# A change to a kernel

A Trainium2 kernel in Tile. Each change is traced through the code before it is run; then its result is given, and at the end why.

## The inputs

From the reference program:

~~~python
D_MODEL = 2048
BATCH = 1
SEQ = 512
DEPTH = 2
D_MIX = D_MODEL
HEAD_DIM = 128
N_HEADS_A = 8
N_HEADS_B = 8
D_A = N_HEADS_A * HEAD_DIM
D_B = N_HEADS_B * HEAD_DIM
IDX_HEADS = 16
IDX_DIM = 64
TOPK_MAX = 256
Q_BLOCK = 128
RET_CHUNK = 128
N_BUCKETS = 32
MAX_EXACT = 16
MAX_DISTANCE = 128
ROPE_BASE = 10000.0
EPS = 1e-6
IN_SIZES = (D_A, HEAD_DIM, HEAD_DIM, D_A, IDX_HEADS * IDX_DIM, IDX_DIM, IDX_HEADS, D_B, D_B, D_B, D_B)
N_IN = 2 * D_A + 2 * HEAD_DIM + IDX_HEADS * IDX_DIM + IDX_DIM + IDX_HEADS + 4 * D_B
kernel_name = "hymba_dsa_retnet_hybrid"
_drawn_inputs = setup_inputs
def setup_inputs(seed: int = 0) -> dict:
    key = jax.random.key(seed)
    ks = jax.random.split(key, 12)
    f32 = jnp.float32
    x = jax.random.normal(ks[0], (BATCH, SEQ, D_MODEL), f32)
    c = jax.random.normal(ks[1], (BATCH, D_MODEL), f32)
    positions = jnp.broadcast_to(jnp.arange(SEQ, dtype=jnp.int32)[None, :], (BATCH, SEQ))
    rel_bias = 0.5 * jax.random.normal(ks[2], (N_BUCKETS, N_HEADS_A), f32)
    norm_gain = 1.0 + 0.05 * jax.random.normal(ks[3], (DEPTH, D_MODEL), f32)
    w_mod = 0.5 * D_MODEL ** -0.5 * jax.random.normal(ks[4], (DEPTH, D_MODEL, 3 * D_MODEL), f32)
    b_mod = 0.02 * jax.random.normal(ks[5], (DEPTH, 3 * D_MODEL), f32)
    w_in = D_MODEL ** -0.5 * jax.random.normal(ks[6], (DEPTH, D_MODEL, N_IN), f32)
    q_norm_gain = 1.0 + 0.05 * jax.random.normal(ks[7], (DEPTH, HEAD_DIM), f32)
    k_norm_gain = 1.0 + 0.05 * jax.random.normal(ks[8], (DEPTH, HEAD_DIM), f32)
    ret_norm_gain = 1.0 + 0.05 * jax.random.normal(ks[9], (DEPTH, D_B), f32)
    w_out = D_MIX ** -0.5 * jax.random.normal(ks[10], (DEPTH, D_MIX, D_MODEL), f32)
    return {"x": x, "c": c, "positions": positions, "rel_bias": rel_bias,
            "norm_gain": norm_gain, "w_mod": w_mod, "b_mod": b_mod, "w_in": w_in,
            "q_norm_gain": q_norm_gain, "k_norm_gain": k_norm_gain,
            "ret_norm_gain": ret_norm_gain, "w_out": w_out}
def setup_inputs(seed=0):
    import zlib
    import numpy as np
    out = dict(_drawn_inputs(seed))
    spreads = {}
    factors = {'rel_bias': 3.762,
     'norm_gain': 2.748,
     'b_mod': 2.718,
     'q_norm_gain': 8.0,
     'k_norm_gain': 8.0,
     'ret_norm_gain': 5.435}
    for name, (base, spread) in spreads.items():
        noise = np.random.default_rng([zlib.crc32(name.encode()), seed]).standard_normal(out[name].shape)
        drawn = base * np.exp(spread * noise) if base else spread * noise
        out[name] = __import__('jax').numpy.asarray(drawn.astype(out[name].dtype))
    for name, factor in factors.items():
        out[name] = (out[name] * factor).astype(out[name].dtype)
    return out
~~~

## The kernel

This version passes the check below. Parts that the changes do not touch are left out, as marked.

~~~python
import math
from collections import deque
from contextlib import ExitStack
import numpy as np
import concourse.bass as bass
import concourse.tile as tile
from concourse import mybir
from concourse._compat import with_exitstack
F32 = mybir.dt.float32
F32R = mybir.dt.float32r
BF = mybir.dt.bfloat16
I32 = mybir.dt.int32
AF = mybir.ActivationFunctionType
OP = mybir.AluOpType
PSUM = bass.MemoryType.PSUM
DRAM = bass.MemoryType.DRAM
AX = mybir.AxisListType
P = 128
T = 512
NB = T // P
D = 2048
KT = D // P
DEPTH = 2
HA = 8
HB = 8
N_IN = 7504
QA, KA, VA, GA, QI, KI, WI, QB, KB, VB, GB = (
    0, 1024, 1152, 1280, 2304, 3328, 3392, 3408, 4432, 5456, 6480)
EPS = 1e-6
NEG = -1e30
REPL = -3e38
TOPK = 128
QT0 = TOPK
GBUFS = 28
BUD = 4.0
MWBUFS = 2
MODN = [{"QA": 0.5, "GA": 1.0, "GB": 1.5, "OUT": 1.65}, {"QA": 1.0, "GA": 1.0}]
DEBUG = False
PLAN = [("S", 0, 0), ("E", 4, 0, 2, 2, 0, 0), ("E", 5, 0, 2, 2, 0, 0), ("S", 0, 1), ("E", 4, 0, 2, 2, 0, 1), ("E", 5, 0, 2, 2, 0, 1),
# ... lines 40 to 46 left out
NE = 8
EARLY = [max(it[3] for it in PLAN if it[0] == "E" and it[1] == i) for i in range(NE)]
RMOD = 4.0
RBIAS, KBIAS = 7.0, 7
REST = [(0, 2, k) for k in range(16)] + [(1, q, k) for k in range(16) for q in (0, 1)] + [(1, 2, k) for k in range(16)]
HVA = 0
M0AHEAD = 4
MX0 = 2
KS = ((0, 1, 2, 3, 8, 9, 12, 13), (4, 5, 6, 7, 10, 11, 14, 15))
WA = 24
AT = {7: [("head", 0, 4), ("head", 4, 8), ("warm", 48)]}
AT_H = 8
AFTER = (0, 2, 1)
WB = 60
WK = 4
NEU = 0
EG = (1, 2, 3, 4, 5, 6, 12, 13)
SUMS = (7, 15)
LOADS = [("x", 0, 8), ("m", 0, 2), ("x", 8, 16), ("m", 0, 4), ("c", 0, 1), ("m", 0, 8), ("c", 1, 3)]
RATE = 390.0
T0, M1 = 28.8, 23.0
CLOCKS = {"SP": 27.0, "ACT": T0 + 1.2, "DVE": T0 + 1.5, "PE": T0}
WB0 = 4
WB1 = 16
WB2 = 14
C_ID, C_C, C_CAUS, C_INV, C_THR, C_BLK, C_ONE, C_END = 0, 128, 144, 272, 273, 274, 278, 406
C_BM, C_NG, C_RG, C_QG, C_KG, C_RB, C_RS, C_TOP, C_ALL = 406, 502, 534, 550, 552, 554, 562, 570, 571
def shape_constants():
# ... lines 75 to 78 left out
    half = 64
# ... lines 80 to 84 left out
    cst[:, C_THR] = np.tile((np.array(thr, np.float64) - 0.5).astype(np.float32), 4)
# ... lines 86 to 95 left out
def laid_out(host):
    cst, dec = shape_constants()
    prm = np.zeros((P, C_ALL - C_END), np.float32)
    def put(c0, rows):
        prm[:, c0 - C_END:c0 - C_END + rows.shape[0]] = rows.T
# ... lines 101 to 107 left out
    put(C_RB, np.tile(rel, (4, 1)).T)
    put(C_RS, np.tile(np.concatenate([np.zeros_like(rel[:1]), rel[:31]]), (4, 1)).T)
    put(C_TOP, np.tile(rel[31], 16)[None])
    seq = [(0, q, k) for k in range(KT) for q in (0, 1)] + REST
# ... lines 112 to 117 left out
class Group:
    def __init__(self, W, cols, kper, kind, nt, act, evac, pool="pj", pre=None, post=None, name="", kr=(0, KT), t0=0):
        self.t0 = t0
        self.W, self.cols, self.kper, self.kind, self.nt = W, cols, kper, kind, nt
        self.act, self.evac, self.pool, self.pre, self.post, self.name = act, evac, pool, pre, post, name
        self.N = sum(w for _, w in cols)
        self.k0, self.k1 = kr
        self.nch = (self.k1 - self.k0) // kper
        self.ps = None
class Product:
    def __init__(self, W, parts, form, act, done, pre=None, name="PROD"):
        self.W, self.parts, self.form, self.act = W, parts, form, act
        self.done, self.pre, self.name = done, pre, name
        self.post, self.nch = None, 2
@with_exitstack
def hybrid_trunk(ctx, tc, xt, positions, wmod, w_in, w_out, w_out1, cst_d, dec_d, out):
    nc = tc.nc
    arena = ctx.enter_context(tc.tile_pool(name="arena", bufs=1))
    ring = ctx.enter_context(tc.tile_pool(name="ring", bufs=3))
    gen = ctx.enter_context(tc.tile_pool(name="gen", bufs=GBUFS))
    small = ctx.enter_context(tc.tile_pool(name="small", bufs=1))
    psum = ctx.enter_context(tc.tile_pool(name="psum", bufs=4, space=PSUM))
    dram = ctx.enter_context(tc.tile_pool(name="dram", bufs=1, space=DRAM))
    ctx.enter_context(tc.manual_schedule(engines={mybir.EngineType.Pool}))
    mm = nc.tensor.matmul
    act = nc.scalar.activation
    stt = nc.vector.scalar_tensor_tensor
    tt = nc.vector.tensor_tensor
    ts = nc.vector.tensor_scalar
    dma = nc.sync.dma_start
    adma = nc.scalar.dma_start
    def G(name, dt=F32):
        return gen.tile([P, T], dt, name=name, tag="g")
    def MW(dt=F32):
        return gen.tile([P, D], dt, name="mw", tag="mw", bufs=MWBUFS)
    def PX(name):
        return psum.tile([P, T], F32, name=name, tag="px")
    def A(i, name, dt=F32):
        return arena.tile([P, T], dt, name=name, tag=f"A{i}")
    def sm(name, n, tag=None, bufs=1, dt=F32):
        return small.tile([P, n], dt, name=name, tag=tag or name, bufs=bufs)
    def f(a):
        return a.bitcast(F32)
    def transposed(o, i, idn):
        nc.tensor.transpose(o, i, idn)
    cst = sm("cst", C_ALL)
    posi = gen.tile([P, T], I32, name="posi", tag="g")
# ... lines 165 to 167 left out
    ident = cst[:, C_ID:C_ID + P]
    caus = cst[:, C_CAUS:C_CAUS + P]
    ones = cst[:, C_ONE:C_ONE + P]
    eps = sm("eps", 1)
# ... lines 172 to 175 left out
    xs_d = [xt.rearrange("(k p) t -> k p t", p=P), dram.tile([KT, P, T], F32, name="xs1")]
    bias_d = dram.tile([NB, P, HA, T], F32, name="bias_d")
# ... lines 178 to 180 left out
    def bm(l, o, n):
        return cst[:, C_BM + 3 * KT * l + o:C_BM + 3 * KT * l + o + n]
    def ng(l, o, n):
        return cst[:, C_NG + KT * l + o:C_NG + KT * l + o + n]
    MD = [sm(f"md{l}", 3 * KT) for l in range(DEPTH)]
    MB = [sm(f"mb{l}", 3 * KT) for l in range(DEPTH)]
    for l in range(DEPTH):
# ... lines 188 to 190 left out
        nc.vector.tensor_copy(MB[l][:, 2 * KT:], bm(l, 2 * KT, KT))
    def mod_col(l, q, k):
        n = 2 * k + q if q < 2 else 2 * KT + k
        return MD[l][:, n:n + 1]
    tasks = deque()
    flags = set()
    def spawn(g):
        tasks.append(g)
    def fill(budget):
        spent = 0.0
        for g in list(tasks):
            if spent >= budget:
                break
            while True:
                r = next(g, None)
                if r is None:
                    tasks.remove(g)
                    break
                cost, again = r
                spent += cost
                if not again or spent >= budget:
                    break
    def need(flag):
        n = 0
        while flag not in flags:
            n += 1
            assert n < 10000 and tasks, flag
            fill(1e9)
        if n:
            print("drained for", flag, n)
    stream = []
    wf, whl = {}, {}
    st = {"dma": 0, "hi": 0, "split": 0, "i": 0, "mod": 0.0}
    form = {}
    def block(g, ch, part):
        s, c0 = part
        return g.W[c0 // 256, 2 * s + ch].rearrange("p (k n) -> p k n", n=256)
    def load_product(i):
        g, ch = stream[i]
        parts = list(g.parts)
        if g.form == "plain":
            wf[i] = ring.tile([P, 1024], F32, name="wf", tag="wf")
# ... lines 233 to 246 left out
    def load_chunk(i):
        g, ch = stream[i]
        if isinstance(g, Product):
            return load_product(i)
        t = G("wf") if i in EG else ring.tile([P, 1024], F32, name="wf", tag="wf")
        v = t[:, :g.kper * g.N].rearrange("p (k n) -> p k n", n=g.N)
        o = 0
        for c0, w in g.cols:
            src = g.W[(g.k0 + ch * g.kper) * P:(g.k0 + (ch + 1) * g.kper) * P, c0:c0 + w]
            dma(v[:, :, o:o + w], src.rearrange("(k p) n -> p k n", p=P))
            o += w
        wf[i] = t
    extra = {}
    def split_hi(i):
        g, ch = stream[i]
        for t, c in extra.pop(i, ()):
            tt(wf[i][:, c], wf[i][:, c], t, op=OP.add)
        n, slot = (1024, i % 4) if isinstance(g, Product) else (g.kper * g.N, 0)
        h = form["x"][:, :1024] if slot == 3 else G("wh", F32R) if i in EG else ring.tile([P, 1024], F32R, name="wh", tag="wh")
        act(h[:, :n], wf[i][:, :n], AF.Copy)
        whl[i] = h
    def split_lo(i):
        g, ch = stream[i]
        n, slot = (1024, i % 4) if isinstance(g, Product) else (g.kper * g.N, 0)
        lo = form["x"][:, 1024:] if slot == 3 else G("wl", F32R) if i in EG else ring.tile([P, 1024], F32R, name="wl", tag="wl")
        tt(lo[:, :n], wf.pop(i)[:, :n], f(whl[i][:, :n]), op=OP.subtract)
        whl[i] = (whl[i], lo)
    def ahead(nd, ns, nh=0):
        while st["dma"] < min(nd, len(stream)):
            load_chunk(st["dma"])
            st["dma"] += 1
        while st["hi"] < min(max(ns, nh), len(stream)):
            split_hi(st["hi"])
            st["hi"] += 1
            if st["split"] < ns:
                split_lo(st["split"])
                st["split"] += 1
        while st["split"] < min(ns, len(stream)):
            split_lo(st["split"])
            st["split"] += 1
    def step(budget=3.0, modn=2):
        i = st["i"]
        st["i"] += 1
        g, ch = stream[i]
        first, last = ch == 0, ch == g.nch - 1
        ahead(i + 5 + isinstance(g, Product), i + 3 + isinstance(g, Product))
        if g.pre:
            g.pre(ch)
        st["mod"] += modn
        state["gate"] = f(whl[max(whl)][1][:, :1])
        while st["mod"] >= 1.0:
            st["mod"] -= 1.0
            next(modgen, None)
        if not last:
            fill(budget)
        chunk_mm(i)
        if g.post:
            g.post(ch)
        if last:
            fill(budget)
            if DEBUG:
                print(i, g.name, [t.__name__ for t in tasks])
    def product_mm(i):
        g, ch = stream[i]
        wh, wl = whl.pop(i)
        if ch == 0:
            g.ps = [psum.tile([P, T], F32, name=f"pj{n}", tag=t) for n, t in enumerate(("pj", "px"))]
        for n in range(2):
            q = g.ps[n][:, :256]
            for kk in range(4):
                ah, al = g.act(4 * ch + kk)
                o = 256 * kk + n * P
                s0, s1 = ch == 0 and kk == 0, ch == 1 and kk == 3
                mm(q, wh[:, o:o + P], ah, start=s0, stop=False)
                mm(q, wl[:, o:o + P], ah, start=False, stop=False)
                mm(q, wh[:, o:o + P], al, start=False, stop=s1)
        if ch == 1:
            g.done([q[:, :256] for q in g.ps])
    def chunk_mm(i, only=None, late=None):
        g, ch = stream[i]
        if isinstance(g, Product):
            return product_mm(i)
        if g.ps is None:
            g.ps = [psum.tile([P, T], F32, name=f"pj{n}", tag=g.pool) for n in range(g.nt)]
        end = only is None or only == g.kper - 1
        last = end and ch == g.nch - 1
        wh, wl = whl.pop(i) if end else whl[i]
        def low(n, k, o, s1):
            ah, al = g.act(k)
            if g.kind == "t":
                mm(g.ps[n][:, g.t0:], wh[:, o + n * P:o + (n + 1) * P], al[:, g.t0:], start=False, stop=s1)
            else:
                mm(g.ps[n][:, :g.N], al[:, n * P:(n + 1) * P], wh[:, o:o + g.N], start=False, stop=s1)
        def high(n, k, o, s0):
            ah, al = g.act(k)
            if g.kind == "t":
                q, o = g.ps[n][:, g.t0:], o + n * P
                mm(q, wh[:, o:o + P], ah[:, g.t0:], start=s0, stop=False)
                mm(q, wl[:, o:o + P], ah[:, g.t0:], start=False, stop=False)
            else:
                q = g.ps[n][:, :g.N]
                mm(q, ah[:, n * P:(n + 1) * P], wh[:, o:o + g.N], start=s0, stop=False)
                mm(q, ah[:, n * P:(n + 1) * P], wl[:, o:o + g.N], start=False, stop=False)
        ks = [(g.k0 + ch * g.kper + kk, kk * g.N) for kk in (range(g.kper) if only is None else (only,))]
        if only is not None:
            for n in range(g.nt):
                high(n, *ks[0], ks[0][0] == g.k0)
        for n in range(g.nt):
            for k, o in ks:
                if only is None:
                    high(n, k, o, k == g.k0)
                low(n, k, o, k == g.k1 - 1)
            if last:
                if late is None:
                    g.evac(n, g.ps[n])
                else:
                    late.append((g.evac, n, g.ps[n]))
        if last:
            g.ps = None
    def mod_add(l, q, k, w, lo=0, hi=D):
        init = mpart["t"] if lo else 0.0
        a = mod_col(l, q, k)
        if hi < D:
            a = mpart["t"] = sm("mp", 1, bufs=4)
        if "gate" in state:
            nc.gpsimd.tensor_copy(a, state["gate"])
        nc.vector.tensor_tensor_reduce(w[:, lo:hi], w[:, lo:hi], cb[:, lo:hi], scale=ng(l, k, 1) if q == 1 else 1.0,
                                       scalar=init, op0=OP.mult, op1=OP.add, accum_out=a)
    def mod_end(l, a, n):
        tt(MD[l][:, a:a + n], MD[l][:, a:a + n], MB[l][:, a:a + n], op=OP.add)
# ... lines 377 to 380 left out
    def mod0_loads(lim=None):
        while m0["load"] < len(steps0):
# ... lines 383 to 387 left out
            if lo == 0:
# ... lines 389 to 396 left out
                else:
                    m0_tile[b] = arena.tile([P, D], F32, name="mw0", tag=f"HP{k[1]}")
# ... lines 399 to 401 left out
    def mod0_add():
        n = m0["add"]
        mod0_loads(n + 1)
        b, lo, hi = steps0[n]
        mod_add(0, b % 2, b // 2, m0_tile[b], lo, hi)
        end = b % 2 == 1 and hi == D
        if end:
            mod_end(0, b - 1, 2)
        m0["add"] += 1
        return b // 2, end
    def mod_rest():
        tiles = {}
        def load(j, lo):
            if j < len(REST):
                if lo == 0:
                    tiles[j] = MW()
                dma(tiles[j][:, lo:lo + D // 2], wmod[2 * KT + j][:, lo:lo + D // 2])
# ... lines 419 to 430 left out
    Hh, Hl = {}, {}
    HP = {}
    def HLT(k, name):
        if k % 2 == 0:
            HP[k // 2] = arena.tile([P, 4 * T], F32R, name=name, tag=f"HP{k // 2}")
        o = 2 * T * (k % 2)
        t = HP[k // 2][:, o:o + 2 * T]
        return t[:, :T], t[:, T:]
    def make_h(l, k, xt, rstd):
        u = G("u")
        hh, hl = HLT(k, "h")
        for c, r in zip(HALF, rstd) if isinstance(rstd, list) else [(slice(0, T), rstd)]:
            stt(u[:, c], xt[:, c], mod_col(l, 1, k), r, op0=OP.mult, op1=OP.mult)
            act(hh[:, c], u[:, c], AF.Identity, bias=mod_col(l, 0, k))
        for c in HALF if isinstance(rstd, list) else [slice(0, T)]:
            stt(hl[:, c], u[:, c], mod_col(l, 0, k), f(hh[:, c]), op0=OP.add, op1=OP.subtract)
        Hh[k], Hl[k] = hh, hl
    def put_y(k, yt, n=T):
        hh, hl = HLT(k, "y")
        act(hh[:, :n], yt[:, :n], AF.Copy)
        tt(hl[:, :n], yt[:, :n], f(hh[:, :n]), op=OP.subtract)
        Hh[k], Hl[k] = hh, hl
    def hact(k):
        return Hh[k], Hl[k]
    def add_sq(ssq, xt, k):
        if k == 0:
            act(ssq, xt, AF.Square)
        else:
            q = G("sq")
            act(q, xt, AF.Square)
            tt(ssq, ssq, q, op=OP.add)
    wz = sm("wz", P, dt=BF)
    nc.vector.memset(wz, 0.0)
    def warm(n, on=None, ps=None):
        if n:
            ps = PX("pw") if ps is None else ps
            if on is not None:
                mm(ps[:, P:P + 1], ones, on, start=True, stop=True)
            for _ in range(n):
                mm(ps[:, :P], wz, wz, start=True, stop=True)
    HALF = (slice(0, T // 2), slice(T // 2, T))
    def rstd_col(pss, n, tag="px", fill=0):
        r = sm("rcol", NB)
        nc.vector.tensor_reduce(r, pss[:, :n].rearrange("p (k j) -> p j k", j=NB), axis=AX.X, op=OP.add)
        act(r, r, AF.Sqrt, bias=eps, scale=1.0 / D)
        nc.vector.reciprocal(r, r)
        if fill:
            fill()
        state["prb"] = []
        for c in HALF:
            pb = psum.tile([P, T], F32, name="prb", tag=tag)[:, c]
            for j in range(2):
                n = c.start // P + j
                mm(pb[:, j * P:(j + 1) * P], r[:, n:n + 1].to_broadcast([P, P]), ident, start=True, stop=True)
            state["prb"].append(pb)
    def copy_rstd():
        state["rstd"] = G("rstd")
        for c, pb in zip(HALF, state.pop("prb")):
            act(state["rstd"][:, c], pb, AF.Copy)
    X = {}
    state = {}
    def load_x(k):
        X[k] = A(k, "xT")
        dma(X[k], xs_d[0][k])
    def row_sums(ps, q, col):
        for j in range(NB):
            mm(ps[:, col + j:col + j + 1], q[:, j * P:(j + 1) * P], ones[:, :1], start=True, stop=True)
        return col + NB
    def bcast_c(i):
        ps = PX("pc")
        for j in range(4):
            n = 4 * i + j
            mm(ps[:, j * P:(j + 1) * P], cs[:, n:n + 1].to_broadcast([P, P]), ident, start=True, stop=True)
        return ps
    def make_xr(k):
        if "prb" in state:
            for c, pb in zip(HALF, state["prb"]):
                tt(X[k][:, c], X[k][:, c], pb, op=OP.mult)
        else:
            tt(X[k], X[k], state["rstd"], op=OP.mult)
    def make_hh(k):
        hh, hl = HLT(k, "h")
        act(hh, X[k], AF.Identity, bias=mod_col(0, 0, k), scale=mod_col(0, 1, k))
        Hh[k], Hl[k] = hh, hl
    def make_hv(k):
        act(X[k], X[k], AF.Identity, bias=mod_col(0, 0, k), scale=mod_col(0, 1, k))
    def make_hl(k):
        tt(Hl[k], X[k], f(Hh[k]), op=OP.subtract)
    def start():
        rot, bias = rot_tables(), bias_tables()
# ... lines 521 to 529 left out
        pss = psum.tile([P, T], F32, name="prs", tag="pj")
        warm(WA, ps=pss[:, P:])
# ... lines 532 to 536 left out
        warm(WB, ps=pss[:, P:])
        def cbs(i):
            v = cb[:, i * T:(i + 1) * T]
            if i % 2:
                nc.vector.tensor_copy(v, pc[i])
            else:
                act(v, pc[i], AF.Copy)
        pk = psum.tile([P, T], F32, name="pk", tag="pj")
        def head(lo, hi):
            for k in range(lo, hi):
                mm(pk[:, :2 * P], cs[:, k:k + 1].to_broadcast([P, P]), m0_tile[k // 8][:, k % 8 * 2 * P:(k % 8 + 1) * 2 * P],
                   start=k == 0, stop=k == KT - 1)
# ... lines 549 to 568 left out
        rstd_col(pss, col, tag="pj", fill=lambda: head(AT_H, KT))
# ... lines 570 to 572 left out
        warm(WK, ps=pss[:, P:])
# ... lines 574 to 587 left out
        return rot, bias
    def early_groups(rot, bias):
        ops, free = [], dict(CLOCKS)
        def op(eng, dur, urg, emit, deps=(), lat=0.12):
            o = {"e": eng, "d": dur, "u": urg, "f": emit, "p": [d for d in deps if d], "l": lat, "end": None}
            ops.append(o)
            return o
        def at(t):
            return {"end": t, "l": 0.0}
        first_k, first_c = {}, {}
        for n, (i, only, ks, _) in enumerate(WORK):
# ... lines 599 to 601 left out
        ms, hh, hl = {}, {}, {}
# ... lines 603 to 683 left out
        for ev, n, ps in final:
            ev(n, ps)
        pos_tables()
        act(onesr, ones, AF.Copy)
        flags.add("pos")
        next(bias)
        for l in range(DEPTH):
            ts(gqk[l], cst[:, C_QG + l:C_QG + l + 1], cst[:, C_KG + l:C_KG + l + 1], P ** -0.5, op0=OP.mult, op1=OP.mult)
        X.clear()
        st.update(i=NS, dma=NS, hi=NS, split=NS)
        while stores:
            stores.popleft()()
        spawn(rot)
        spawn(bias)
    groups = []
    def pre_l1(ch):
        if ch == 0:
            warm(WB2)
            make_h(1, 0, X[0], state["prb"])
            make_h(1, 1, X[1], state["prb"])
            copy_rstd()
        if ch < 7:
            for k in (2 * ch + 2, 2 * ch + 3):
                make_h(1, k, X[k], state["rstd"])
        if ch == 7:
            X.clear()
    tab = {}
    stores = deque()
    def rot_tables():
        pos = tab["pos"]
        ang, n, r = G("ang"), G("nn"), G("rr")
        ts(ang, pos, cst[:, C_INV:C_INV + 1], None, op0=OP.mult)
        magic = 12582912.0
        ts(n, ang, 1.0 / (2 * math.pi), magic, op0=OP.mult, op1=OP.add)
        ts(n, n, magic, None, op0=OP.subtract)
        c1 = 6.28125
        c2 = float(np.float32(2 * math.pi - c1))
# ... lines 721 to 735 left out
        tt(r, r, n, op=OP.add)
# ... lines 737 to 768 left out
    UNITS = [(j, q) for j in reversed(range(NB)) for q in range(8)]
    def indicators(j, q, dve=False, room=None):
        w = P * (j + 1)
        ind = []
        for i in range(2):
            t = room[:, 2 * T * i:2 * T * i + 2 * T] if room is not None else gen.tile([P, 2 * T], BF, name="ind", tag="g")
# ... lines 775 to 783 left out
    def unit_mm(j, q, ind, dve=False):
        w = P * (j + 1)
        ps = PX("pb")
        for i in range(3):
            for tau in (3, 2, 1, 0):
                mm(ps[32 * tau:32 * tau + 32, :w], tab["parts"][dve][i], ind[tau],
                   start=i == 0, stop=i == 2, tile_position=(0, 32 * tau))
        return j, q, ps
    def unit_end(j, q, ps):
        w = P * (j + 1)
        bt = G("bt")
        act(bt[:, :w], ps[:, :w], AF.Identity, bias=tab["top"])
        def store():
            dma(bias_d[j].rearrange("(q r) h s -> q (r h) s", q=8)[q][:, :w], bt[:, :w])
        stores.append(store)
    def bias_tables():
        yield 0.0, False
        left = UNITS[NEU:]
        while left:
            pair, left = left[:2 - len(left) % 2], left[2 - len(left) % 2:]
            room = gen.tile([P, 2 * D], BF, name="mw", tag="mw", bufs=MWBUFS)
# ... lines 805 to 816 left out
    def layer(l):
        W_in, W_out = w_in[l], (w_out, w_out1)[l]
        first = l == 0
        L = {}
        def evac_s(j, ps):
            if j == 0:
                L["VH"], L["VL"] = G("vah", F32R), G("val", F32R)
# ... lines 824 to 868 left out
        SAB = {}
        def evac_qi(base):
            def ev(n, ps):
                nt = base + n
                sa = A(2 * nt, "sa", F32R)
                sb = A(2 * nt + 1, "sb", F32R)
                c = slice(QT0, T)
                act(sa[0:64, c], ps[0:64, c], AF.Copy)
                act(sb[64:128, c], ps[64:128, c], AF.Copy)
                tt(sa[64:128, c], ps[0:64, c], f(sa[0:64, c]), op=OP.subtract)
                tt(sb[0:64, c], ps[64:128, c], f(sb[64:128, c]), op=OP.subtract)
                SAB[nt] = (sa, sb)
                spawn(idx_task(nt))
            return ev
        done_idx = []
        def idx_task(nt):
            while ("ki", l) not in flags:
                yield 0.0, False
# ... lines 887 to 906 left out
        def topk_task():
            L["mask"] = {0: caus}
            for j in range(1, NB):
                w = P * (j + 1)
                a = L["acc"][j]
                m8 = sm("m8", 8, bufs=2)
                for r in range(TOPK // 8):
                    nc.vector.max(m8, a[:, :w])
                    nc.vector.match_replace(a[:, :w], m8, a[:, :w], REPL)
                    yield 2 * (w + 66) / 960, True
                ts(a[:, :w], a[:, :w], -2e38, NEG, op0=OP.is_ge, op1=OP.mult)
                L["mask"][j] = a
            flags.add(("mask", l))
            yield 0.3, False
        vc = {}
        def evac_vb(half):
            def ev(j, ps):
                m = sm("vm", 4, bufs=2)
                v4 = ps.rearrange("p (h e) -> p h e", e=P)
                nc.vector.tensor_reduce(m, v4, axis=AX.X, op=OP.add)
                ts(m, m, 1.0 / P, None, op0=OP.mult)
                t = G("vc")
                tt(t.rearrange("p (h e) -> p h e", e=P), v4,
                   m.unsqueeze(2).to_broadcast([P, 4, P]), op=OP.subtract)
                vc[half, j] = t
            return ev
        def evac_qk(g):
            got = {}
            def ev(n, ps):
                if n == 0 and first:
                    need("rot")
                if n == 0 and g == 0:
                    need(("idx", l))
                b = A(2 * n, "rb_")
                t = A(8 + 2 * g + n, "ra_") if 2 * g + n < 8 else G("ra_")
                act(b[0:64], ps[64:128], AF.Copy)
                act(b[64:128], ps[0:64], AF.Copy)
                tt(t, ps, tab["cos"], op=OP.mult)
                got[n] = (b, t)
                if n == 3:
                    spawn(rot_task(g, got))
            return ev
        def rot_task(g, got):
            hl = {}
            for n in (0, 2, 1, 3):
# ... lines 952 to 959 left out
                if n == 2:
                    spawn(ret_task(2 * g, hl[0], hl[2]))
                if n == 3:
                    spawn(ret_task(2 * g + 1, hl[1], hl[3]))
                yield 1.8, n in (0, 1)
        def ret_task(h, q, k):
            (qh, ql), (kh, kl) = q, k
            while h > 0 and ("sc", l, h - 1) not in flags:
                yield 0.0, False
            dk, dk2 = G("dec"), G("dec2")
            dma(dk, dec_d[h][:, :T])
            dma(dk2, dec_d[h][:, T:])
            vh, vl = G("vh", F32R), G("vl", F32R)
            o = (h % 4) * P
            for j in range(NB):
                v = vc[h // 4, j][:, o:o + P]
                act(vh[:, j * P:(j + 1) * P], v, AF.Copy)
                tt(vl[:, j * P:(j + 1) * P], v, f(vh[:, j * P:(j + 1) * P]), op=OP.subtract)
            yield 0.8, True
            S = {}
            def scores(ps, o, j, c0):
                n = T - c0
                kb = slice(j * P, (j + 1) * P)
                dst = ps[:, o:o + n]
                mm(dst, kh[:, kb], qh[:, c0:], start=True, stop=False)
                mm(dst, kh[:, kb], ql[:, c0:], start=False, stop=False)
                mm(dst, kl[:, kb], qh[:, c0:], start=False, stop=True)
            def split(ps, d, width):
                s, sh, sl = G("s"), G("sh", F32R), G("sl", F32R)
                tt(s[:, :width], ps[:, :width], d[:, :width], op=OP.mult)
                act(sh[:, :width], s[:, :width], AF.Copy)
                tt(sl[:, :width], s[:, :width], f(sh[:, :width]), op=OP.subtract)
                return sh, sl
            ps = PX("psc")
            scores(ps, 0, 0, 0)
            a = split(ps, dk, T)
# ... lines 996 to 1036 left out
        Y = {}
        def evac_qa(g):
            got = {}
            def ev(j, ps):
                if j == 0:
                    need(("sc", l, HB - 1))
                    got["ss"] = sm("ssq4", 4 * NB, bufs=2)
                q = got[j] = G("qtok")
                act(q, ps, AF.Copy)
                scr = G("qsq")
                for n in range(4):
                    act(scr[:, :P], ps[:, n * P:(n + 1) * P], AF.Square,
                        accum_out=got["ss"][:, 4 * j + n:4 * j + n + 1])
                if j == NB - 1:
                    spawn(rq_task(g, got))
# ... lines 1052 to 1089 left out
            def logits(ps, o, j):
                w = max(P * (j + 1), 256)
                qb = slice(j * P, (j + 1) * P)
                dst = ps[:, o:o + w]
                mm(dst, qh[:, qb], L["KH"][:, :w], start=True, stop=False)
                mm(dst, qh[:, qb], L["KL"][:, :w], start=False, stop=False)
                mm(dst, ql[:, qb], L["KH"][:, :w], start=False, stop=True)
            def soft(j, ps, o):
                t, bo = bt[j]
                w = P * (j + 1)
                v = t[:, bo:bo + w]
                mx, su = sm("mx", 1, bufs=6), sm("su", 1, bufs=6)
                tt(v, ps[:, o:o + w], v, op=OP.add)
                nc.vector.tensor_tensor_reduce(v, v, L["mask"][j][:, :w], scale=1.0, scalar=-3e38,
                                               op0=OP.add, op1=OP.max, accum_out=mx)
                ts(mx, mx, -1.0, None, op0=OP.mult)
                act(v, v, AF.Exp, bias=mx, accum_out=su)
                nc.vector.reciprocal(su, su)
                Lt[j] = (v, su)
# ... lines 1109 to 1129 left out
        def value_task(h):
            V = [prob.pop(h), prob.pop(h + 1)]
            PT = {}
            def turned(*parts):
                ps = PX("ptr")
                hi, lo = G("pth", F32R), G("ptl", F32R)
                o = 0
                for k, qs in parts:
                    PT[k, qs[0] // 2] = (hi, lo, o, qs)
                    for j in qs:
                        for v in V:
                            transposed(ps[:, o:o + P], v[j][0][:, k * P:(k + 1) * P], ident)
                            o += P
                act(hi, ps, AF.Copy)
                tt(lo, ps, f(hi), op=OP.subtract)
            def values(half):
                ps = PX("patt")
                keys = [k for k in range(NB) if (k, half) in PT]
# ... lines 1148 to 1172 left out
        def evac_g(base):
            def ev(n, ps):
                k = base + n
                need(("att", l, k) if k < 8 else ("ret", l, k - 8))
                s = G("silu")
                act(s, ps, AF.Silu)
                tt(Y[k], Y[k], s, op=OP.mult)
            return ev
        def post_last(ch):
            for k in (2 * ch, 2 * ch + 1) if ch < 6 else (12, 13, 14, 15) if ch == 7 else ():
                if first:
                    put_y(k, Y.pop(k))
                else:
                    put_y(k, Y[k], 256 if k in KS[0] else T)
            if not first and ch >= 2:
                for m in (1, 3, 2):
                    form_t(m, ch - 2)
        Q = 256
        TF = {}
# ... lines 1192 to 1213 left out
        def strassen(g):
# ... lines 1215 to 1217 left out
            def plain(s, c):
                return lambda k: (Hh[KS[s][k]][:, c], Hl[KS[s][k]][:, c])
            def tform(m):
                return lambda k: TF[m, k]
            def xin(ch):
                if ch == 0:
                    for n in range(4):
                        t = r[n] = A(KS[0][4 * (g % 2) + n], "xr") if g else G("xr")
                        dma(t, xs_d[l][4 * g + n])
                    if g == 0:
                        L["ng"] = sm("ng", KT)
                        ts(L["ng"], MD[l][:, 2 * KT:], -1.0, None, op0=OP.mult)
            def gate(n, c, v, q):
                stt(r[n][:, c], v, q[:, 4 * g + n:4 * g + n + 1], r[n][:, c], op0=OP.mult, op1=OP.add)
            pos = MD[l][:, 2 * KT:]
            put = dma if g == 3 else nc.gpsimd.dma_start
            def d1(q):
                for i in range(2):
                    a = r["a", i] = G("pa")[:, :Q]
                    act(a, q[i], AF.Copy)
                    gate(i, lo, q[i], pos)
            def d2(q):
                for i in range(2):
                    gate(i, lo, q[i], pos)
            def d5(q):
                r["q5"] = q
            def d6(q):
                for i in range(2):
                    a = r["a", i]
                    tt(a, a, q[i], op=OP.subtract)
                    c = r["c", i] = G("pc")[:, :Q]
                    tt(c, r["q5"][i], a, op=OP.add)
            def d7(q):
                for i in range(2):
                    gate(2 + i, lo, q[i], L["ng"])
                    gate(2 + i, hi, q[i], L["ng"])
            def d3(q):
                for i in range(2):
                    gate(i, hi, q[i], pos)
                    put(out[(4 * g + i) * P:(4 * g + i + 1) * P, :], r[i])
            def d4(q):
                for i in range(2):
                    gate(2 + i, hi, r["c", i], L["ng"])
                    gate(2 + i, lo, r["a", i], L["ng"])
                    gate(i, hi, r["c", i], pos)
                    gate(2 + i, lo, q[i], L["ng"])
                    put(out[(4 * g + 2 + i) * P:(4 * g + 3 + i) * P, :], r[2 + i])
            at = {0: [(1, 6), (1, 7)], 1: [(3, 6), (3, 7)], 2: [(2, 6), (2, 7)],
                  4: [(4, 0)], 5: [(4, 1), (4, 2)], 6: [(4, 3)], 7: [(4, 4), (4, 5)], 8: [(4, 6)], 9: [(4, 7)]}
            def pre(n):
                def p(ch):
                    if n == 0:
                        xin(ch)
                    if g == 0:
                        for v in at.get(2 * n + ch, ()):
                            form_t(*v)
                return p
            seq = [([(0, N1)], "plain", plain(0, lo), d1),
# ... lines 1276 to 1280 left out
                   ([(1, N1)], "more", plain(1, hi), d3)]
            return [Product(W_out, *v, pre=pre(n)) for n, v in enumerate(seq)]
        xr = {}
        ss = {}
        def pre_out(g):
            def pre(ch):
                if ch == 0:
                    for n in range(4):
                        t = G("xr")
                        dma(t, xs_d[l][4 * g + n])
                        xr[4 * g + n] = t
            return pre
        def evac_out(g):
            def ev(n, ps):
                k = 4 * g + n
                t = A(k, "xn") if first else G("xo")
                stt(t, ps, mod_col(l, 2, k), xr.pop(k), op0=OP.mult, op1=OP.add)
                if first:
                    X[k] = t
                    if k == 0:
                        ss["t"] = G("ssq")
                    if k < KT - 2:
                        add_sq(ss["t"], t, k)
                        if k == KT - 5:
                            act(sm("dummy", 1), ss["t"][:, :1], AF.Sqrt)
                    else:
                        q = G("sq")
                        act(q, t, AF.Square)
                        if k == KT - 2:
                            ss["q"] = q
                        else:
                            pss = PX("prs")
                            row_sums(pss, ss.pop("t"), 0)
                            row_sums(pss, ss.pop("q"), NB)
                            warm(WB0)
                            row_sums(pss, q, 2 * NB)
                            warm(WB1, q[:, :1])
                            rstd_col(pss, 3 * NB)
                    dma(xs_d[1][k], t)
                else:
                    dma(out[k * P:(k + 1) * P, :], t)
            return ev
        gs = []
        S = Group(W_in, [(KA, 256), (KI, 80)], 2, "tok", 4, hact, evac_s, pre=None if first else pre_l1, name="S")
        part = {}
        def keep(key, t0):
            def ev(n, ps):
                t = G("part")
                act(t[:, t0:], ps[:, t0:], AF.Copy)
                part[key, n] = t
            return ev
        def joined(keys, evac, base=0, t0=0):
            def ev(n, ps):
                t = G("join")
                tt(t[:, t0:], ps[:, t0:], part.pop(keys[n])[:, t0:], op=OP.add)
                evac(base + n, t)
            return ev
        if first:
            def more(key, t0):
                def ev(n, ps):
                    t = part[key, n][:, t0:]
                    tt(t, ps[:, t0:], t, op=OP.add)
                return ev
            made = {}
            for it in PLAN:
# ... lines 1346 to 1351 left out
                else:
                    _, e, a, b, kper, ch = it[:6]
                    only = it[6] if len(it) > 6 else None
                    if (e, a, b) not in made:
                        cols = [(QI + 256 * e, 256)] if e < 4 else [(QB + P * (e - 4), P), (KB + P * (e - 4), P)]
                        t0 = QT0 if e < 4 else 0
                        made[e, a, b] = Group(W_in, cols, kper, "t", 2, hact, (more if a else keep)(e, t0), pool="px", name="B",
                                              kr=(a, b), t0=t0)
                    g = made[e, a, b]
                    if (e, a, b, ch) not in made:
                        made[e, a, b, ch] = len(gs)
                        gs.append((g, ch))
                    i = made[e, a, b, ch]
                g, ch = gs[i]
                k0 = g.k0 + ch * g.kper
                ks = range(k0, k0 + g.kper) if only is None else [k0 + only]
                WORK.append((i, only, ks, len(ks) * (1.85 if g is S else 1.05 if g.t0 else 1.36)))
            seq = [Group(W_in, [(QI + 512 * i, 512)], 2, "t", 4, hact,
                         joined([(2 * i, 0), (2 * i, 1), (2 * i + 1, 0), (2 * i + 1, 1)], evac_qi(4 * i), t0=QT0),
                         name="Q3", kr=(EARLY[2 * i], KT), t0=QT0) for i in range(2)]
        else:
            seq = [S] + [Group(W_in, [(QI + 512 * g, 512)], 2, "t", 4, hact, evac_qi(4 * g), name="QI", t0=QT0)
                         for g in range(2)]
        seq += [Group(W_in, [(VB + 512 * g, 512)], 2, "tok", 4, hact, evac_vb(g), name="VB") for g in range(2)]
        for g in range(4):
            cols = [(QB + 256 * g, 256), (KB + 256 * g, 256)]
            if first and 4 + 2 * g < NE:
                keys = [(4 + 2 * g, 0), (5 + 2 * g, 0), (4 + 2 * g, 1), (5 + 2 * g, 1)]
                seq.append(Group(W_in, cols, 2, "t", 4, hact, joined(keys, evac_qk(g)), name="QK",
                                 kr=(EARLY[4 + 2 * g], KT)))
            else:
                seq.append(Group(W_in, cols, 2, "t", 4, hact, evac_qk(g), name="QK"))
        seq += [Group(W_in, [(QA + 512 * g, 512)], 2, "tok", 4, hact, evac_qa(g), name="QA") for g in range(2)]
        seq += [Group(W_in, [(GA + 512 * g, 512)], 2, "t", 4, hact, evac_g(4 * g), name="GA") for g in range(2)]
        seq += [Group(W_in, [(GB + 512 * g, 512)], 2, "t", 4, hact, evac_g(8 + 4 * g),
                      post=post_last if g == 1 else None, name="GB") for g in range(2)]
        if first:
            seq += [Group(W_out, [(512 * g, 512)], 2, "t", 4, hact, evac_out(g), pre=pre_out(g), name="OUT")
                    for g in range(4)]
        else:
            seq += [p for g in range(4) for p in strassen(g)]
        for g in seq:
            gs += [(g, ch) for ch in range(g.nch)]
        return gs
    n0 = None
    WORK = []
    SLACK = {"DVE": 0.25, "ACT": 0.2, "SP": 0.3}
    for l in range(DEPTH):
        gs = layer(l)
        stream.extend(gs)
        if l == 0:
            n0, NS = len(gs), max(w[0] for w in WORK) + 1
    S0 = stream[0][0]
    with tc.manual_schedule():
        early_groups(*start())
# ... lines 1407 to 1411 left out
_INS = ["x", "c", "positions", "rel_bias", "norm_gain", "w_mod", "b_mod", "w_in",
        "q_norm_gain", "k_norm_gain", "ret_norm_gain", "w_out"]
def kernel(**inputs):
# ... lines 1415 to 1418 left out
    for name, a in laid_out({n: np.ascontiguousarray(inputs[n]) for n in _INS}).items():
        arrays[f"in_{name}_dram"] = a
        args.append(nc.dram_tensor(f"in_{name}_dram", a.shape, mybir.dt.from_np(a.dtype),
                                   kind="ExternalInput").ap())
    args.append(nc.dram_tensor("out_0_dram", (D, T), F32, kind="ExternalOutput").ap())
# ... lines 1424 to 1428 left out
~~~

## The check

Each version is built for the chip and then run in the instruction-level simulator with its race detector on. The run must end, and the outputs must be finite and agree with the reference within bounds. A version can fail by a data race, a semaphore race, a deadlock, NaN or inf, wrong values, a read of memory that it has not written, or a refusal by the build. The simulator fills memory that was never written with NaN and refuses most reads of bytes that still belong to an earlier tile. Tile gives a tile its slot at its first write; tiles of one tag take their slots in the order in which the code first writes them, while other ready work may be reordered; a deadlock over slots is found when the kernel is built.

## Change 1, to the kernel above

~~~diff
--- before.py
+++ after.py
@@ -289,7 +289,14 @@
         st["i"] += 1
         g, ch = stream[i]
         first, last = ch == 0, ch == g.nch - 1
-        ahead(i + 5 + isinstance(g, Product), i + 3 + isinstance(g, Product))
+        if g.name == "EDGE" and last:
+            edge(i)
+            ahead(i + 5, i + 3)
+            return
+        if not (g.name == "VB0" and ch == 1):
+            ahead(i + 5 + isinstance(g, Product), i + 3 + isinstance(g, Product))
+        if g.name == "EDGE":
+            return
         if g.pre:
             g.pre(ch)
         st["mod"] += modn
@@ -299,7 +306,12 @@
             next(modgen, None)
         if not last:
             fill(budget)
-        chunk_mm(i)
+        if g.name == "VB0" and ch < 2:
+            token_half(i, ch)
+            if ch:
+                ahead(i + 5, i + 3)
+        else:
+            chunk_mm(i)
         if g.post:
             g.post(ch)
         if last:
@@ -322,6 +334,43 @@
                 mm(q, wh[:, o:o + P], al, start=False, stop=s1)
         if ch == 1:
             g.done([q[:, :256] for q in g.ps])
+    def edge(i):
+        g, _ = stream[i]
+        w = [whl.pop(i - 1), whl.pop(i)]
+        for half, c in enumerate(HALF):
+            for pr in range(2):
+                ps = PX("pe")
+                for m in range(2):
+                    q = ps[:, 2 * P * m:2 * P * m + 2 * P]
+                    for k in range(g.k0, g.k1):
+                        ah, al = g.act(k)
+                        wh, wl = w[(k - g.k0) // 2]
+                        o = T * (k % 2) + (2 * pr + m) * P
+                        mm(q, wh[:, o:o + P], ah[:, c], start=k == g.k0, stop=False)
+                        mm(q, wl[:, o:o + P], ah[:, c], start=False, stop=False)
+                        mm(q, wh[:, o:o + P], al[:, c], start=False, stop=k == g.k1 - 1)
+                g.evac(half, pr, ps)
+            g.post(half)
+    def token_half(i, ch):
+        g, _ = stream[i]
+        if ch == 0:
+            g.ps = [psum.tile([P, T], F32, name=f"pj{n}", tag=g.pool) for n in range(g.nt)]
+        for half in range(1 + ch):
+            if half:
+                g.half()
+            for x in (i - 1, i)[half == 0 and ch:] if ch else (i,):
+                wh, wl = whl[x]
+                for n in (2 * half, 2 * half + 1):
+                    q = g.ps[n]
+                    for kk in range(2):
+                        k, o = 2 * (x - i + ch) + kk, kk * T
+                        ah, al = g.act(k)
+                        a, b = ah[:, n * P:(n + 1) * P], al[:, n * P:(n + 1) * P]
+                        mm(q, a, wh[:, o:o + T], start=k == 0, stop=False)
+                        mm(q, a, wl[:, o:o + T], start=False, stop=False)
+                        mm(q, b, wh[:, o:o + T], start=False, stop=False)
+        if ch:
+            whl.pop(i - 1), whl.pop(i)
     def chunk_mm(i, only=None, late=None):
         g, ch = stream[i]
         if isinstance(g, Product):
@@ -445,6 +494,15 @@
         for c in HALF if isinstance(rstd, list) else [slice(0, T)]:
             stt(hl[:, c], u[:, c], mod_col(l, 0, k), f(hh[:, c]), op0=OP.add, op1=OP.subtract)
         Hh[k], Hl[k] = hh, hl
+    def make_h2(k, half, r):
+        c = HALF[half]
+        u = G("u")[:, :2 * P]
+        if half == 0:
+            Hh[k], Hl[k] = HLT(k, "h")
+        hh, hl = Hh[k][:, c], Hl[k][:, c]
+        stt(u, X[k][:, c], mod_col(1, 1, k), r, op0=OP.mult, op1=OP.mult)
+        act(hh, u, AF.Identity, bias=mod_col(1, 0, k))
+        stt(hl, u, mod_col(1, 0, k), f(hh), op0=OP.add, op1=OP.subtract)
     def put_y(k, yt, n=T):
         hh, hl = HLT(k, "y")
         act(hh[:, :n], yt[:, :n], AF.Copy)
@@ -696,13 +754,34 @@
         spawn(rot)
         spawn(bias)
     groups = []
+    def norm_half(half, ssq, qs):
+        pss = psum.tile([P, T], F32, name="prs", tag="pj")
+        for n, q in enumerate([ssq[:, HALF[half]]] + qs):
+            for j in range(2):
+                mm(pss[:, 2 * n + j:2 * n + j + 1], q[:, j * P:(j + 1) * P], ones[:, :1], start=True, stop=True)
+        r = sm("rcol2", 2, bufs=2)
+        nc.vector.tensor_reduce(r, pss[:, :10].rearrange("p (k j) -> p j k", j=2), axis=AX.X, op=OP.add)
+        act(r, r, AF.Sqrt, bias=eps, scale=1.0 / D)
+        nc.vector.reciprocal(r, r)
+        pb = psum.tile([P, T], F32, name="prb", tag="pj")[:, :2 * P]
+        for j in range(2):
+            mm(pb[:, j * P:(j + 1) * P], r[:, j:j + 1].to_broadcast([P, P]), ident, start=True, stop=True)
+        if half == 0:
+            state["rstd"] = G("rstd")
+        state["half"] = pb
+    def copy_half(half):
+        act(state["rstd"][:, HALF[half]], state.pop("half"), AF.Copy)
+    def second_half():
+        pb = state["half"]
+        make_h2(0, 1, pb)
+        make_h2(1, 1, pb)
+        copy_half(1)
+        for k in (2, 3):
+            make_h2(k, 1, state["rstd"][:, HALF[1]])
+        for k in (4, 5):
+            make_h(1, k, X[k], state["rstd"])
     def pre_l1(ch):
-        if ch == 0:
-            warm(WB2)
-            make_h(1, 0, X[0], state["prb"])
-            make_h(1, 1, X[1], state["prb"])
-            copy_rstd()
-        if ch < 7:
+        if 1 < ch < 7:
             for k in (2 * ch + 2, 2 * ch + 3):
                 make_h(1, k, X[k], state["rstd"])
         if ch == 7:
@@ -921,13 +1000,13 @@
         vc = {}
         def evac_vb(half):
             def ev(j, ps):
-                m = sm("vm", 4, bufs=2)
-                v4 = ps.rearrange("p (h e) -> p h e", e=P)
-                nc.vector.tensor_reduce(m, v4, axis=AX.X, op=OP.add)
-                ts(m, m, 1.0 / P, None, op0=OP.mult)
+                if (half, j) == (0, 0):
+                    vc["m"] = sm("vm", HB * NB, bufs=1)
+                m = vc["m"][:, (NB * half + j) * 4:(NB * half + j) * 4 + 4]
                 t = G("vc")
-                tt(t.rearrange("p (h e) -> p h e", e=P), v4,
-                   m.unsqueeze(2).to_broadcast([P, 4, P]), op=OP.subtract)
+                for n in range(4):
+                    act(t[:, n * P:(n + 1) * P], ps[:, n * P:(n + 1) * P], AF.Identity, accum_out=m[:, n:n + 1])
+                ts(m, m, -1.0 / P, None, op0=OP.mult)
                 vc[half, j] = t
             return ev
         def evac_qk(g):
@@ -973,8 +1052,9 @@
             o = (h % 4) * P
             for j in range(NB):
                 v = vc[h // 4, j][:, o:o + P]
-                act(vh[:, j * P:(j + 1) * P], v, AF.Copy)
-                tt(vl[:, j * P:(j + 1) * P], v, f(vh[:, j * P:(j + 1) * P]), op=OP.subtract)
+                m = vc["m"][:, (NB * (h // 4) + j) * 4 + h % 4:(NB * (h // 4) + j) * 4 + h % 4 + 1]
+                act(vh[:, j * P:(j + 1) * P], v, AF.Identity, bias=m)
+                stt(vl[:, j * P:(j + 1) * P], v, m, f(vh[:, j * P:(j + 1) * P]), op0=OP.add, op1=OP.subtract)
             yield 0.8, True
             S = {}
             def scores(ps, o, j, c0):
@@ -1293,35 +1373,42 @@
         def evac_out(g):
             def ev(n, ps):
                 k = 4 * g + n
-                t = A(k, "xn") if first else G("xo")
+                if g == 3:
+                    stt(xr[k], ps, mod_col(l, 2, k), xr[k], op0=OP.mult, op1=OP.add)
+                    return
+                t = X[k] = A(k, "xn")
                 stt(t, ps, mod_col(l, 2, k), xr.pop(k), op0=OP.mult, op1=OP.add)
-                if first:
-                    X[k] = t
-                    if k == 0:
-                        ss["t"] = G("ssq")
-                    if k < KT - 2:
-                        add_sq(ss["t"], t, k)
-                        if k == KT - 5:
-                            act(sm("dummy", 1), ss["t"][:, :1], AF.Sqrt)
-                    else:
-                        q = G("sq")
-                        act(q, t, AF.Square)
-                        if k == KT - 2:
-                            ss["q"] = q
-                        else:
-                            pss = PX("prs")
-                            row_sums(pss, ss.pop("t"), 0)
-                            row_sums(pss, ss.pop("q"), NB)
-                            warm(WB0)
-                            row_sums(pss, q, 2 * NB)
-                            warm(WB1, q[:, :1])
-                            rstd_col(pss, 3 * NB)
-                    dma(xs_d[1][k], t)
-                else:
-                    dma(out[k * P:(k + 1) * P, :], t)
+                if k == 0:
+                    ss["t"] = G("ssq")
+                add_sq(ss["t"], t, k)
+                if k == KT - 5:
+                    act(sm("dummy", 1), ss["t"][:, :1], AF.Sqrt)
+                dma(xs_d[1][k], t)
             return ev
+        def edge_out(half, pr, ps):
+            for m in range(2):
+                k = 12 + 2 * pr + m
+                if half == 0:
+                    X[k] = A(k, "xn")
+                t = X[k][:, HALF[half]]
+                stt(t, ps[:, 2 * P * m:2 * P * m + 2 * P], mod_col(l, 2, k), xr[k][:, HALF[half]], op0=OP.mult, op1=OP.add)
+                q = G("sq")[:, :2 * P]
+                act(q, t, AF.Square)
+                ss.setdefault(half, []).append(q)
+        def edge_post(half):
+            norm_half(half, ss["t"], ss.pop(half))
+            if half == 0:
+                for k in (0, 1):
+                    make_h2(k, 0, state["half"])
+                copy_half(0)
+            else:
+                for k in (2, 3):
+                    make_h2(k, 0, state["rstd"][:, HALF[0]])
+                for k in range(12, KT):
+                    dma(xs_d[1][k], X[k])
+                    xr.pop(k)
         gs = []
-        S = Group(W_in, [(KA, 256), (KI, 80)], 2, "tok", 4, hact, evac_s, pre=None if first else pre_l1, name="S")
+        S = Group(W_in, [(KA, 256), (KI, 80)], 2, "tok", 4, hact, evac_s, name="S")
         part = {}
         def keep(key, t0):
             def ev(n, ps):
@@ -1372,7 +1459,12 @@
         else:
             seq = [S] + [Group(W_in, [(QI + 512 * g, 512)], 2, "t", 4, hact, evac_qi(4 * g), name="QI", t0=QT0)
                          for g in range(2)]
-        seq += [Group(W_in, [(VB + 512 * g, 512)], 2, "tok", 4, hact, evac_vb(g), name="VB") for g in range(2)]
+        vb = [Group(W_in, [(VB + 512 * g, 512)], 2, "tok", 4, hact, evac_vb(g), name="VB") for g in range(2)]
+        if first:
+            seq += vb
+        else:
+            vb[0].name, vb[0].pre, vb[0].half = "VB0", pre_l1, second_half
+            seq = [vb[0]] + seq + [vb[1]]
         for g in range(4):
             cols = [(QB + 256 * g, 256), (KB + 256 * g, 256)]
             if first and 4 + 2 * g < NE:
@@ -1386,8 +1478,9 @@
         seq += [Group(W_in, [(GB + 512 * g, 512)], 2, "t", 4, hact, evac_g(8 + 4 * g),
                       post=post_last if g == 1 else None, name="GB") for g in range(2)]
         if first:
-            seq += [Group(W_out, [(512 * g, 512)], 2, "t", 4, hact, evac_out(g), pre=pre_out(g), name="OUT")
-                    for g in range(4)]
+            seq += [Group(W_out, [(512 * g, 512)], 2, "t", 4, hact, evac_out(g), pre=pre_out(g), name="OUT",
+                          kr=(0, 12 if g == 3 else KT)) for g in range(4)]
+            seq += [Group(W_out, [(1536, 512)], 2, "t", 4, hact, edge_out, post=edge_post, name="EDGE", kr=(12, KT))]
         else:
             seq += [p for g in range(4) for p in strassen(g)]
         for g in seq:
~~~

### Trace

1. The diff in order.
   - `step`: branches for "EDGE" and "VB0".
   - `edge`: PSUM tag px, W_out rows for k 12..15.
   - `token_half`: tag pj, the first two chunks of VB0.
   - `make_h2`: halves of the HP tiles.
   - `norm_half`, `copy_half`, `second_half`: tags pj, rcol2, and `state["half"]`, `state["rstd"]`.
   - `pre_l1`: now only ch 2..6 and the clear at 7.
   - `evac_vb` and `ret_task`: mean kept as a bias column in `vm`, 32 columns.
   - `evac_out`, `edge_out`, `edge_post`: x rows 12..15 finished in halves.
   - Group lists: OUT 3 shortened to k 0..11, EDGE added, layer 1 begins with VB0.

2. Stream count. OUT had 4·8 = 32 chunks. It now has 8+8+8+6 = 30, plus EDGE's 2, which is 32. Layer 1 only permutes equal groups. Product uses `i % 4` as a slot, so every Product index keeps its residue.

3. Ring slots (3 each of wf, wh, wl). Call EDGE's first index e. Step e runs `ahead(e+5, e+3)`, so weights e, e+1, e+2 are live. Step e+1 first runs `edge`, which pops e and e+1, and only then `ahead(e+6, e+4)`. For VB0 at v = e+2: step v splits up to v+2, which gives v, v+1, v+2 live. Step v+1 skips the early `ahead`; `token_half` reads and pops v and v+1; then `ahead(v+6, v+4)` reuses their slots. Could `state["gate"] = f(whl[max(whl)][1]...` meet an unsplit entry at v+1? `ahead` brings hi and split to the same index, so v+2 is a pair. No fourth slot is asked for before a release.

4. `edge` indexing. For k = 13, `w[(13-12)//2]` is the first chunk and o = 512 + (2·pr+m)·128, matching the `(k n)` layout with N = 512. Outputs are 256 columns, twice per px bank. Group m = 0 ends with stop at k = 15 before m = 1 starts in the bank. The Trainium skill says a first matmul clears the bank's bits, not its data, so m = 0's finished sums stay.

5. OUT 3's partial sum. `stt(xr[k], ps, mod_col(l, 2, k), xr[k], ...)` leaves x + gate·partial in xr, not popped. `edge_out` adds gate·rest to it and writes X[k], both halves over half 0 and 1. The sum equals the former one. One PSUM input, so the instruction is legal. xr is popped only in `edge_post(1)`, after the last read.

6. Does `edge_post(0)` overwrite operands that half 1 still needs? It remaps Hh[0], Hh[1] and allocates HP0. Half 1 of `edge` calls `g.act(k)` for k 12..15, in HP6 and HP7. The y tiles in HP0 had their last reads in OUT 3, issued earlier. `edge_post(1)` takes HP1 the same way. HP6 and HP7 are replaced in `pre_l1` at ch 5 and 6.

7. `norm_half`. ssq holds k 0..11 (`add_sq` for g < 3); four q tiles hold 12..15. Columns 2n+j with n 0..4 make 10, and `pss[:, :10]` viewed with j=2 sums five values for each of two token blocks. Every column was written by a start/stop matmul. The broadcast of r through ident gives 256 columns in pb, as `rstd_col` did.

8. pj slots (4). The first writes run pss0, pb0, pss1, pb1, then VB0's ps[0], ps[1] at ch 0. pss0 was last read by the reduction and pb0 by `copy_half(0)`, so two slots are free. pb1 stays until `second_half`. ps[2] and ps[3] are first written at ch 1 after `g.half()`, whose `copy_half(1)` is pb1's last read. The `tile()` calls for ps[2], ps[3] come earlier, but the slot is taken at the first write. No cycle.

9. `token_half` by hand. ch 0: half 0, x = v, n 0 and 1, k 0 and 1, start at k = 0. ch 1, half 0: slice `[1:]`, x = v+1, k = 2·1+kk = 2, 3, no start. Half 1: slice `[False:]` keeps both, k 0..3 for n 2 and 3, start at k = 0. Each n has its own bank. Then `chunk_mm` from ch 2 starts at k = 4 with start false, and stops at k = 15. All three split products occur.

10. Who writes h before each read? Half 0 of k 0, 1: `edge_post(0)`. Half 0 of k 2, 3: `edge_post(1)`, from rstd's first half, copied by then. Half 1 of k 0..3, and k 4, 5 whole: `second_half`, where `copy_half(1)` precedes the rstd reads. At ch 2 `pre_l1` makes 6, 7 while 4, 5 are used; at ch 6 it makes 14, 15 for ch 7. No gap appears. S and QI follow with all h ready, and `A(2 * nt, "sa")` replaces X only after `X.clear()` and its last readers.

11. Modulation columns. EDGE returns before `st["mod"]` advances, so are layer 1's shift and scale columns done? The OUT entry 1.65 covers 30 steps: 49.5. With QA 16·0.5, GA 16·1 and GB 16·1.5 the sum is 97.5. The first 48 REST items are loaded in two halves each, 96 advances if one half is one advance. That would still cover (1,1,15), barely. The body of `mod_rest` and the driver are left out, so the exact need cannot be read; the printed numbers show no shortfall.

12. The V mean. `accum_out=m[:, n:n+1]` sums each head, `ts` multiplies by -1/128, and `ret_task` indexes (4·(h//4)+j)·4 + h%4, the same column for head h. Largest index 31 of 32. vh = v+m and vl = v+m−vh, the former centred value. `vm` has one buffer; layer 1's first write is at VB0, after layer 0's retention tasks, which `need(("ret", ...))` drains before GB's evacuation. No live reader is lost.

13. Stores. xs_d[1] rows 0..11 go in `evac_out` and 12..15 in `edge_post(1)`; all 16 exist before layer 1's `xin`. New SBUF is about a hundred bytes a partition.

14. Weighing: no printed line yields a fault. The riskiest new access is VB0's four pj banks against the pb1 still held, closed by `copy_half(1)` standing before the first write of ps[2]. The remaining doubt is step 11's thin count. The forecast is that the version should pass.

Verdict before the run: it passes the check (chance of passing: 77 in 100).

### Result

The version passed the check.

## Why change 1 passed

A near version read memory that it had not written, or went out of bounds:

~~~text
RuntimeError: Attempt to read data for sbuf tensor rstd_8972 (id: 1325) accessed memory that's potentially conflicting with
  - sq_7983 (line 150, id: 1181)
~~~

From that version to this one:

~~~diff
--- before.py
+++ after.py
@@ -779,6 +779,8 @@
         for k in (2, 3):
             make_h2(k, 1, state["rstd"][:, HALF[1]])
+        for k in (4, 5):
+            make_h(1, k, X[k], state["rstd"])
     def pre_l1(ch):
-        if 0 < ch < 7:
+        if 1 < ch < 7:
             for k in (2 * ch + 2, 2 * ch + 3):
                 make_h(1, k, X[k], state["rstd"])
~~~

The change fills `state["rstd"]` in two halves. `copy_half(0)` runs in `edge_post(0)`, and `copy_half(1)` only inside `second_half`, which `token_half` calls as `g.half()` at ch 1. In `step`, `g.pre(ch)` stands before `token_half(i, ch)`, so at ch 1 `pre_l1` runs while columns 256 to 511 of `rstd` are still unwritten.

The passing version keeps `pre_l1` out of that trip with `if 1 < ch < 7:` and makes k 4 and 5 in `second_half`, after `copy_half(1)`. They are first used at ch 2, so that is early enough.

The near version had `0 < ch < 7`, so ch 1 called `make_h(1, k, X[k], state["rstd"])` for k 4 and 5. That call reads all 512 columns. The tile had taken its slot at the first-half write. The message names the pair, a read of `rstd_8972` against `sq_7983`, an earlier tile. That fits the second half, which still held the `sq` bytes (the columns are likely; the message does not print them).

The deciding rule comes from the check and the message: most reads of bytes that still belong to an earlier tile are refused, this one among them.

On a chip. No chip run of this version is shown, and a pass in the simulator leaves that open.

The trace in hindsight. The forecast was right. Step 10 decided it: it put half 1 of k 0 to 3 and all of k 4 and 5 in `second_half`, "where `copy_half(1)` precedes the rstd reads", and that is the order the near version broke. Recounted and holding: 30 + 2 = 32 chunks, 5·2 = 10 sum columns, `vm` index 31 of 32, and 8 + 16 + 24 + 49.5 = 97.5. Step 14 named the `pj` banks as the riskiest access; the near run shows the break in `rstd`, whose closing line is also `copy_half(1)`. Step 11 rested on left-out lines of `mod_rest` and a guess of one advance per half; the pass settles that doubt for the simulator.

To carry over. When a tile that was written whole is instead written in halves at different steps, list every reader of its full width and check that each is emitted after the second half's write, including hooks such as `g.pre(ch)` that run before the step's main body.
